# A change to a kernel

A Trainium2 kernel in raw Bass. Each change is traced through the code before it is run; then its result is given, and at the end why.

## The inputs

From the reference program:

~~~python
D_MODEL = 1024
BATCH = 1
SEQ = 512
DEPTH = 1
CHUNK = 64
D_MIX = D_MODEL
HEAD_DIM = 64
D_RWKV = D_MIX // 2
D_SB = D_MIX - D_RWKV
H_RWKV = D_RWKV // HEAD_DIM
H_SB = D_SB // HEAD_DIM
DECAY_LORA = 64
ICLR_LORA = 64
GATE_LORA = 128
VRES_LORA = 32
C_RWKV = 3 * D_RWKV + DECAY_LORA + ICLR_LORA + GATE_LORA
C_IN = C_RWKV + 3 * D_SB
SB_BLOCK = 128
N_EXPERTS = 32
TOP_K = 4
D_FF_EXPERT = D_MODEL
SWIGLU_ALPHA = 1.702
SWIGLU_LIMIT = 7.0
MOE_BLOCK = 128
NORM_EPS = 1e-6
GN_EPS = 1e-5 * HEAD_DIM
L2_EPS = 1e-12
CONV_WIDTH_A = D_MODEL // 2
CONV_K = 3
N_HEADS = 8
N_KV_GROUPS = 2
HEADS_PER_GROUP = N_HEADS // N_KV_GROUPS
ATTN_WIDTH = N_HEADS * HEAD_DIM
KV_WIDTH = N_KV_GROUPS * HEAD_DIM
CMP_BLOCK = 32
CMP_STRIDE = 16
SEL_BLOCK = 64
N_SEL = 16
WINDOW = 512
Q_BLOCK = 128
N_NSA_BRANCH = 3
ROPE_THETA = 10000.0
D_FF = 2816
N_MERGE = 2
EPS = 1e-6
NEG = -1e30
FORCE = 1e9
IN_COLS = sum(SPLIT_SIZES)
_drawn_inputs = setup_inputs
def setup_inputs(seed=0):
    out = dict(first_inputs(seed))
    for name, value in second_inputs(seed + 1).items():
        if name != "x":
            out[name + "_2"] = value
    return out
def setup_inputs(seed=0):
    import zlib
    import numpy as np
    out = dict(_drawn_inputs(seed))
    spreads = {}
    factors = {'norm1_g': 4.444,
     'decay_up': 2.854,
     'iclr_a0': 3.349,
     'k_k': 15.176,
     'lnx_w': 29.619,
     'lnx_b': 28.436,
     'q_norm_g': 6.024,
     'k_norm_g': 8.0,
     'sb_out_g': 18.217,
     'router_b': 15.018,
     'exp_b1': 8.0,
     'exp_b2': 25.41,
     'norm1_g_2': 3.165,
     'q_norm_g_2': 34.812,
     'k_norm_g_2': 34.208,
     'cmp_k_pe_2': 23.743,
     'cmp_v_pe_2': 33.072,
     'norm2_g_2': 15.36,
     'ffn_conv_b_2': 22.551,
     'norm2_g': 4.672}
    for name, (base, spread) in spreads.items():
        noise = np.random.default_rng([zlib.crc32(name.encode()), seed]).standard_normal(out[name].shape)
        drawn = base * np.exp(spread * noise) if base else spread * noise
        out[name] = jnp.asarray(drawn.astype(out[name].dtype))
    for name, factor in factors.items():
        out[name] = (out[name] * factor).astype(out[name].dtype)
    return out
~~~

## The kernel

This version passes the check below. Parts that the changes do not touch are left out, as marked.

~~~python
from contextlib import ExitStack
import numpy as np
import concourse.bass as bass
from concourse import mybir
ALU = mybir.AluOpType
ACT = mybir.ActivationFunctionType
AX = mybir.AxisListType
F32 = mybir.dt.float32
I32 = mybir.dt.int32
U32 = mybir.dt.uint32
BF16 = mybir.dt.bfloat16
P = 128
T = 512
D = 1024
KD = D // P
NT = T // P
HD = 64
NH = 8
EXPERTS = 32
TOP_K = 4
FF = 1024
C_RWKV = 1792
NZ = C_RWKV // P
FF2 = 2816
KF = FF2 // P
N_CMP = 31
CMP_BLOCK, CMP_STRIDE = 32, 16
TURN = float(2 * np.pi)
TURN_PARTS = (6.28125, float(np.float32(0.0019350051879882812)), float(np.float32(2 * np.pi - 6.28125 - 0.0019350051879882812)))
ROUNDER = 1.5 * 2.0 ** 23
PI_LOW = 3.1415925
DECAY_K = float(np.exp(-0.5))
NORM_EPS = 1e-6
GN_EPS = 1e-5 * HD
L2_EPS = 1e-12
NEG = -1e30
MAX_CHUNK = 4096
SLOTS = 6
QT4 = 4
SG = 32
GROUPS = 3
CAP = GROUPS * SG
MAX_PASS = -(-T // CAP)
VEC_COLS = dict(c=KD, norm1_g=KD, norm2_g=KD, ada_b=48, shift_mu=NZ, decay_w0=4, iclr_a0=4, k_k=4, k_a=4, r_k=4,
# ... lines 45 to 53 stand in the diff
    for name, n in cols.items():
        out[name] = at
        at += n
    return out, at
VEC_AT, VEC_N = offsets({**VEC_COLS, **ROW_COLS})
CONST_AT, CONST_N = offsets(CONST_COLS)
def constants():
    c = np.zeros((P, CONST_N), np.float32)
    def put(name, value):
        c[:, CONST_AT[name]:CONST_AT[name] + CONST_COLS[name]] = value
    i = np.arange(P)
    row, col = i[:, None], i[None, :]
    put("ident", row == col)
    put("head_ones", row // HD == col // HD)
    put("ones", 1.0)
    put("neg_tri", -1.0 * (row >= col))
    put("neg_ones", -1.0)
    put("strict", row < col)
    put("incl", row <= col)
    put("incl_too", row <= col)
    put("sb_mask", np.where(row < col, 0.0, NEG))
    r64, c64 = row % HD, i[None, :HD]
    for k in range(6):
        s = 2 ** k
        c[:, CONST_AT["level"] + k * HD:CONST_AT["level"] + (k + 1) * HD] = ((r64 // s) % 2 == 1) & (c64 // s == r64 // s - 1)
    c[:, CONST_AT["level"]:CONST_AT["level"] + HD] = (c64 % 2 == 1) & (r64 == c64 - 1)
    put("eye", r64 == c64)
    put("hsel", np.concatenate([2 * n + row // HD == i[None, :16] for n in range(HEAD_TILES)], 1))
    put("iota", col)
    put("causal", np.where(col <= row, 0.0, NEG))
    end = np.arange(32) * CMP_STRIDE + CMP_BLOCK - 1
    ok = np.stack([end[None, :] <= (row + P * q) for q in range(4)], 1)
    put("cmp_bias", np.where(ok, 0.0, NEG).reshape(P, -1))
    put("cmp_mask", ok.reshape(P, -1))
    put("inv_freq", (np.float32(10000.0) ** (-np.arange(32, dtype=np.float32) / np.float32(32)))[None, :])
    put("expert", np.arange(EXPERTS)[None, :])
    put("token", QT4 * np.concatenate([np.concatenate([i[:, None], np.full((P, 1), t * P - T)], 1) for t in range(NT)], 1))
    put("quarter", row // SG + QT4 * T)
    put("eps", np.array([[NORM_EPS, GN_EPS, 0.0, 0.0]]))
    at = CONST_AT["eps"]
    c[:, at + 2] = np.where(i < NH, 1.0, 1.0 / HD)
    c[:, at + 3] = np.where(i < NH, HD * NORM_EPS, NORM_EPS)
    return c
def head_rows():
    i, m = np.arange(16)[:, None], np.arange(P)[None, :]
    return np.concatenate([i == 2 * n + m // HD for n in range(HEAD_TILES)], 1).astype(np.float32)
class Plan:
    def __init__(self, keys, fixed):
        self.at = {k: i for i, k in enumerate(keys)}
        assert len(self.at) == len(keys)
        self.banks, self.turns, used, free = {}, {}, [0] * 8, 0
        for k in keys:
            if k in fixed:
                b = fixed[k]
            else:
                b, free = free, (free + 1) % 4
            self.banks[k], self.turns[k] = b, used[b]
            used[b] += 1
    def bank(self, key):
        return self.banks[key]
    def turn(self, key):
        return self.turns[key]
def chunk_plan():
    ada = lambda n: ("ada", n)
    win = lambda n: ("win", n)
    return [(ada(0), 2, None), (ada(1), 3, None), (ada(2), 4, None), (ada(3), 5, None), (win("lora"), 0, None), (win("k"), 1, None),
# ... lines 120 to 122 left out
WIN = dict(lora=(1536, [12, 13]), k=(512, [4, 5, 6, 7]), r=(0, [0, 1, 2, 3]), q=(1792, [14, 15, 16, 17]), sk=(2304, [18, 19, 20, 21]),
# ... lines 124 to 149 left out
    before = [[("gu", KF - 5, 3)] * 2, [("gu", KF - 3, 3)] * 2, [("fd", 0, 7), ("fd", 0, 3)], [("fd", 1, 7), ("fd", 1, 3)]]
# ... lines 151 to 181 left out
def program(nc, a, out):
# ... lines 183 to 226 left out
    with ExitStack() as ctx:
# ... lines 228 to 234 left out
        cst = sb("cst", [P, CONST_N])
# ... lines 236 to 244 left out
        def const(name, n=None):
            at = CONST_AT[name]
            return cst[:, at:at + (n or CONST_COLS[name])]
# ... lines 248 to 253 left out
        ident = const("ident")
        ones = const("ones")
        head_ones = const("head_ones")
        eps = lambda j: cst[:, CONST_AT["eps"] + j:CONST_AT["eps"] + j + 1]
        tables_in, x_in, up_in = (sem(n) for n in ("tables_in", "x_in", "up_in"))
# ... lines 259 to 380 left out
        token = small[:, 4:4 + NT].bitcast(BF16).rearrange("p (t i) -> p t i", t=NT)
# ... lines 382 to 466 left out
        before = {}
# ... lines 468 to 493 left out
        def down_w(q, k, f):
            at = MAX_CHUNK + (q % 2) * 2 * HK * 256 + k * HK * 256
            return ring[:, at:at + HK * 256].rearrange("p (k n) -> p k n", n=256)[:, :, f * P:(f + 1) * P]
        def down_sum(q, i):
            n = 4 * (q % 2) + i
            at = MAX_CHUNK + 4 * HK * 256 + n * HK * P if n < 6 else (n - 6) * HK * P
            return ring[:, at:at + HK * P].rearrange("p (k n) -> p k n", n=P)
        def slot2(name, k, width):
            at = place2[name][0] * MAX_CHUNK
            return ring[:, at:at + k * width].rearrange("p (k n) -> p k n", k=k)
        def w_part(m, k, f):
            at = f * 256 + (m % 2) * P
            return slot2(("fi", m // 2), KD, 512)[:, 4 * k:4 * k + 4, at:at + P]
        def gate_w(g, k, f):
            at = (g % 2) * 256 + f * P
            return slot2(("mg", g // 2), KD, 512)[:, 4 * k:4 * k + 4, at:at + P]
        def out_w(g, k, f):
            at = (2 * g + f) * P
            return slot2(("w_o", k), 4, D)[:, :, at:at + P]
        mix_all = A(20, 8).rearrange("p (k t) -> p k t", t=T)
        mix_part = lambda k, t: mix_all[:, 4 * k:4 * k + 4, t * HALF:(t + 1) * HALF]
        mix_sum = lambda i: (A(0, 2), A(2, 2), A(28, 2), A(30, 2))[i].rearrange("p (k t) -> p k t", k=4)
        def loaded2(eng, name):
            eng.wait_ge(slot_in[place2[name][0]], place2[name][1])
        def sb_part(first, kt):
            x, lo = ((0, 0), (1, 0), (2, 0), (1, 384))[kt]
            return bank[first + x][:, lo:lo + T - P * kt]
        def sb_logits(kt):
            return sb_part(2, kt)
        def sb_sums(kt):
            return sb_part(5, kt)
        sb_out = bank[4][:, 256:512]
        def sb_e(h, kt):
            at = (h % 2) * 1280 + (0, 512, 896, 1152)[kt]
            return ring[:, at:at + T - P * kt]
        def sb_w(kt):
            at = 5 * T + (0, 512, 896, 1152)[kt]
            return ring[:, at:at + T - P * kt]
        wo_slot = lambda i: R(24 - 8 * i, 8).rearrange("p (k n) -> p k n", k=4)
        o_tok = R(8, 4).rearrange("p (t n) -> p t n", t=4)
        def recurrence_steps():
            out = [("am", 1, r) for r in (2, 3)]
            for k in range(NT):
                out += [("w", k), ("u", k), ("sy", k)]
                out += [("am", k + 2, r) for r in range(4)] if k + 2 < NT else []
            return out
        def pieces_of(h):
            pieces = ["logits"] * (h + 1 < NH) + ["low", "high"] + ["values"] * (h > 0)
            at = sum(4 - (i == 0) for i in range(h))
            steps = recurrence_steps()
            return [(x, steps[at + n] if at + n < len(steps) else None) for n, x in enumerate(pieces)]
        ACT_DONE = 4 * KD + 5
        def sums_down(q, i):
            return ALL_SUMS + 4 * KF + (((1, 2, 3, 6), (4, 5, 7, 8))[q][i] if q < 2 else 4 * q + i + 1)
        EARLY = 6
        def intra_bank(n, j):
            return bank[5 + j] if n < EARLY and n % 2 else bank[j]
        block = ctx.enter_context(nc.Block())
        def tile_evacuated(eng, key):
            eng.wait_ge(evac[plan.bank(key)], plan.turn(key) + 1)
        @block.sync
        def _(sp):
            sp.dma_start(vec[:, :], a["vecs"]).then_inc(tables_in, 16)
            sp.dma_start(u_pos[:, :], a["positions"]).then_inc(tables_in, 16)
            ada_w = a["ada_w"][0].rearrange("(k p) n -> p k n", p=P)
            w_in = a["w_in"][0].rearrange("(k p) n -> p k n", p=P)
# ... lines 560 to 567 stand in the diff
                if after is not None and kind == "ada" and s == 2 or kind == "win" and type(after) is int:
                    sp.wait_ge(ada_used, after + 1)
                elif after is not None:
                    sp.wait_ge(filled, plan.at[after] + 1)
                lo = 512 * i if kind == "ada" else WIN[i][0]
                width = 256 if i == "lora" else 512
                src = (ada_w if kind == "ada" else w_in)[:, :, lo:lo + width]
                dst = ring[:, s * MAX_CHUNK:s * MAX_CHUNK + KD * width].rearrange("p (k n) -> p k n", k=KD)
                sp.dma_start(dst, src).then_inc(slot_in[s], 16)
                if (kind, i) == ("win", "k"):
                    sp.wait_ge(h_ready, KD)
                    sp.wait_ge(tables_act, 2)
                    sp.wait_ge(up_in, 48)
                    sp.dma_start(head_back, a["head_rows"]).then_inc(up_in, 16)
            w_out = a["w_out"][0].rearrange("(k p) n -> p k n", p=P)
            sp.wait_ge(y_mm, NT)
            sp.wait_ge(s_mm, NT)
            sp.dma_start(wo_slot(0), w_out[:, 0:4, :]).then_inc(wo_in, 16)
            sp.wait_ge(filled, plan.at["yT", NT - 1] + 1)
            sp.wait_ge(wo_in, 16)
            sp.dma_start(wo_slot(1), w_out[:, 4:8, :]).then_inc(wo_in, 16)
            sp.wait_ge(tables_act, 2)
            sp.wait_ge(qkn_ready, HEAD_TILES)
            sp.dma_start(router_w, a["router_w"][0].rearrange("(k p) e -> p k e", p=P)).then_inc(moe_in, 16)
            w1_d = a["exp_w1"][0].rearrange("e (k p) n -> e k p n", p=P)
            w2_d = a["exp_w2"][0].rearrange("e (q p c) n -> e q p (c n)", p=P, c=2)
            sp.wait_ge(filled, plan.at["wo", KD - 1] + 1)
            sp.sem_inc(w1_free, QT4 * KD)
            sp.sem_inc(w2_free, QT4 * KD)
            def load_w1(it, e):
                for k in range(KD):
                    sp.wait_ge(w1_free, it * (QT4 * KD) + QT4 * (k + 1))
                    sp.dma_start(w1_slot(k), w1_d[bass.ds(e, 1), k].rearrange("o p n -> p (o n)")).then_inc(w1_in[k], 16)
            def load_w2(it, e):
                for q in range(QT4):
                    sp.wait_ge(w2_free, it * (QT4 * KD) + QT4 * (2 * q + 2))
                    sp.dma_start(w2_pair(q), w2_d[bass.ds(e, 1), q].rearrange("o p n -> p (o n)")).then_inc(w2_in[q], 16)
            load_w1(0, 0)
            sp.wait_ge(rows_in, 16 * GROUPS)
            load_w2(0, 0)
            sp.wait_ge(lin_ready, 1)
            sp.dma_start(B2, a["exp_b2"][0]).then_inc(moe_in, 16)
            sp.wait_ge(npass_ready, 1)
            passes = sp.value_load(n_pass[0:1, 0:1], min_val=1, max_val=MAX_PASS)
            last = sp.value_load(n_pass[0:1, 1:2], min_val=EXPERTS - 1, max_val=MAX_PASS * EXPERTS - 1)
            load_w1(1, 1)
            with sp.Fori(0, last - 1) as i:
                load_w1(i + 2, (i + 2) % EXPERTS)
                load_w2(i + 1, (i + 1) % EXPERTS)
            load_w2(last, EXPERTS - 1)
            w_in2 = a["w_in_2"][0].rearrange("(k p) n -> p k n", p=P)
            w_fi = a["w_ffn_in_2"][0].rearrange("(k p) n -> p k n", p=P)
            w_fo = a["w_ffn_out_2"][0].rearrange("(k p) n -> p k n", p=P)
            w_a = a["w_a_out_2"][0].rearrange("(k p) n -> p k n", p=P)
            w_b = a["w_b_out_2"][0].rearrange("(k p) n -> p k n", p=P)
            w_o = a["w_o_2"][0].rearrange("(k p) n -> p k n", p=P)
            for r in range(TOP_K):
                sp.wait_ge(yr_last[r], passes * 16)
            for name, _ in chunks2:
                if before[name]:
                    sp.wait_ge(filled, plan.at[before[name]] + 1)
                got = slot_in[place2[name][0]]
                if name == "q2":
                    sp.dma_start(slot2(name, KD, 512), w_in2[:, :, Q2:Q2 + 512]).then_inc(got, 16)
                elif name == "kv2":
                    sp.dma_start(slot2(name, KD, 512), w_in2[:, :, KV2:KV2 + 512]).then_inc(got, 16)
                elif name == "kc":
                    sp.dma_start(slot2(name, KD, 280)[:, :, 0:256], w_in2[:, :, KC:KC + 256]).then_inc(got, 16)
                    sp.dma_start(slot2(name, KD, 280)[:, :, 256:280], w_in2[:, :, G_NSA:G_NSA + 24]).then_inc(got, 16)
                elif name in ("ac", "ax", "ab"):
                    at = {"ac": A_C, "ax": A_X, "ab": A_B}[name]
                    sp.dma_start(slot2(name, KD, 512), w_in2[:, :, at:at + 512]).then_inc(got, 16)
                elif name in ("wa", "wb"):
                    sp.dma_start(slot2(name, 4, D), w_a if name == "wa" else w_b).then_inc(got, 16)
                elif name[0] == "mg":
                    at = G_MERGE + name[1] * 512
                    sp.dma_start(slot2(name, KD, 512), w_in2[:, :, at:at + 512]).then_inc(got, 16)
                elif name[0] == "w_o":
                    sp.dma_start(slot2(name, 4, D), w_o[:, 4 * name[1]:4 * name[1] + 4, :]).then_inc(got, 16)
                elif name[0] == "fi":
                    for i in range(2):
                        at = i * FF2 + name[1] * 256
# ... lines 650 to 717 left out
        def _(act):
# ... lines 719 to 729 left out
            def root(stage):
                if stage != 2:
                    act.wait_ge(ss_done, (1, 2, None, 3)[stage])
                act.activation(rstd, bank[SS_BANK[stage]][:, :], ACT.Sqrt, scale=1.0 / D, bias=eps(0)).then_inc(rs_ready, 1)
# ... lines 734 to 740 left out
            act.wait_ge(x_in, 32)
# ... lines 742 to 800 left out
            act.activation(qkr, bank[b][0:16, :], ACT.Sqrt, scale=eps(2)[0:16], bias=eps(3)[0:16]).then_inc(evac[b], 1)
# ... lines 802 to 816 left out
            for g in range(NT):
                act.activation(XTF[g][HD:P, :, 0:HD], ones[HD:P, None, 0:HD].to_broadcast([HD, NH, HD]), ACT.Copy, scale=0.0)
# ... lines 819 to 855 left out
            for h in range(NH):
                if h == NH - 2:
                    act.wait_ge(var_ready, NT)
                    act.activation(ystd, yvar, ACT.Sqrt, scale=1.0 / HD, bias=eps(1)).then_inc(std_ready, 1)
# ... lines 860 to 869 left out
            act.activation(ostd, ovar, ACT.Sqrt, scale=1.0 / HD, bias=eps(0)).then_inc(std_ready, 1)
# ... lines 871 to 901 left out
            def expert(j, e):
# ... lines 903 to 905 left out
            with act.Fori(0, passes) as j:
                load_b1(0)
                with act.Fori(0, EXPERTS - 1) as e:
                    expert(j, e)
                    act.wait_ge(lin_ready, j * EXPERTS + (e + 2))
                    load_b1(e + 1)
                expert(j, EXPERTS - 1)
# ... lines 913 to 923 left out
            act.activation(nmax[:, 0:48], nmax[:, 0:48], ACT.Sqrt, scale=1.0 / HD, bias=eps(0)).then_inc(qn_rt, 1)
# ... lines 925 to 959 left out
            for i, (g, n) in enumerate(GATE_PRODUCTS):
                if i == 7:
                    act.wait_ge(kc_sq, 1)
                    act.activation(cstat[0:N_CMP, 0:2], cstat[0:N_CMP, 0:2], ACT.Sqrt, scale=1.0 / HD, bias=eps(0)[0:N_CMP]).then_inc(kc_rt, 1)
# ... lines 964 to 1062 left out
        def _(dve):
# ... lines 1064 to 1177 left out
                dve.tensor_tensor(x, x, bank[b][:, 0:HALF], ALU.add).then_inc(evac[b], 1)
            def add_gate(g, n):
                f, lo, kept = {2: (0, 0, 1), 5: (1, HALF, 7), 3: (0, HALF, 6)}[n]
                key = ("mh", g, n)
                dve.wait_ge(filled, plan.at[key] + 1)
                tile_evacuated(dve, ("mh", g, kept))
                x = gate_tile(g, f)[:, lo:lo + HALF]
                dve.tensor_tensor(x, x, bank[plan.bank(key)][:, 0:HALF], ALU.add).then_inc(evac[plan.bank(key)], 1)
            def add_step(g, n):
                if n == 2:
                    add_gate(g, 2)
                elif n == 7:
                    add_gate(g, 5)
                elif n == 3:
                    add_gate(g, 3)
                    if g % GATE_PAIRS + 2 < GATE_PAIRS:
                        sum_gate_w(g + 2)
            def norm_plain(stage, name):
                dve.wait_ge(rs_ready, stage + 1)
                link(dve.reciprocal(rstd, rstd))
                for k in range(KD):
                    dve.scalar_tensor_tensor(out=hT[:, k, :], in0=xT[:, k, :], scalar=col(name, k), in1=rstd,
                                             op0=ALU.mult, op1=ALU.mult).then_inc(h_ready, 1)
            def scale_tiles():
                for k in range(KD):
                    dve.tensor_tensor(hT[:, k, :], xT[:, k, :], rstd, ALU.mult).then_inc(scaled_ready, 1)
            dve.wait_ge(tables_in, 32)
            dve.tensor_scalar(omka, vec[:, VEC_AT["k_a"]:VEC_AT["k_a"] + 4], -1.0, 1.0, ALU.mult, ALU.add)
            dve.tensor_scalar(omu, vec[:, VEC_AT["shift_mu"]:VEC_AT["shift_mu"] + NZ], -1.0, 1.0, ALU.mult, ALU.add)
            dve.wait_ge(tables_act, 1)
            dve.tensor_tensor(cond, sigc, vec[:, VEC_AT["c"]:VEC_AT["c"] + KD], ALU.mult).then_inc(tables_dve, 1)
            dve.wait_ge(tables_dve, 1)
            def angles():
                dve.wait_ge(x_in, 32)
                link(dve.tensor_copy(small[:, 120:124], u_pos[:, :]))
                ang, turns = trig[:, 128:256], trig[:, 256:384]
                for t in range(NT):
                    ins = dve.tensor_scalar(ang[:, t * 32:(t + 1) * 32], const("inv_freq"), small[:, 120 + t:121 + t], None, ALU.mult)
                link(ins)
                link(dve.tensor_scalar(turns, ang, 1.0 / TURN, ROUNDER, ALU.mult, ALU.add))
                link(dve.tensor_scalar(turns, turns, ROUNDER, None, ALU.subtract))
                for part in TURN_PARTS:
                    link(dve.scalar_tensor_tensor(out=ang, in0=turns, scalar=-part, in1=ang, op0=ALU.mult, op1=ALU.add))
                link(dve.tensor_scalar(ang, ang, PI_LOW, -PI_LOW, ALU.min, ALU.max))
                link(dve.tensor_scalar(trig[:, 0:128], ang, TURN / 4, None, ALU.add))
                link(dve.tensor_scalar(turns, trig[:, 0:128], TURN / 2, -TURN, ALU.is_gt, ALU.mult))
                link(dve.tensor_tensor(trig[:, 0:128], trig[:, 0:128], turns, ALU.add))
                dve.tensor_scalar(trig[:, 0:128], trig[:, 0:128], PI_LOW, -PI_LOW, ALU.min, ALU.max).then_inc(tables_dve, 1)
            def ada(n):
                s = slot_of["ada", n]
                dve.wait_ge(slot_in[s], 16 * load_of["ada", n])
                if n >= 2:
                    dve.wait_ge(mod_mm, n - 1)
                w = ring[:, s * MAX_CHUNK:(s + 1) * MAX_CHUNK].rearrange("p (k n) -> p k n", k=KD)
                link(dve.tensor_scalar(acc[n % 2], w[:, 0, :], cond[:, 0:1], None, ALU.mult))
                for k in range(1, KD - 1):
                    link(dve.scalar_tensor_tensor(out=acc[n % 2], in0=w[:, k, :], scalar=cond[:, k:k + 1], in1=acc[n % 2],
                                                  op0=ALU.mult, op1=ALU.add))
                k = KD - 1
                dve.scalar_tensor_tensor(out=acc[n % 2], in0=w[:, k, :], scalar=cond[:, k:k + 1], in1=acc[n % 2],
                                         op0=ALU.mult, op1=ALU.add).then_inc(ada_used, 1)
            def modulation(lo, hi, chunks_done):
                dve.wait_ge(mod_mm, chunks_done)
                link(dve.tensor_tensor(mod[:, lo:hi], bank[5][:, lo:hi], vec[:, VEC_AT["ada_b"] + lo:VEC_AT["ada_b"] + hi], ALU.add))
            ada(0)
            ada(1)
# ... lines 1244 to 1249 stand in the diff
            dve.scalar_tensor_tensor(out=gain[:, :], in0=mod[:, 8:16], scalar=1.0, in1=vec[:, VEC_AT["norm1_g"]:VEC_AT["norm1_g"] + KD],
                                     op0=ALU.add, op1=ALU.mult).then_inc(scaled_ready, 1)
            scale_tiles()
            def shift(m):
                b = plan.bank(("z", m))
                dve.wait_ge(z_scaled, SHIFTED.index(m) + 1)
                dve.scalar_tensor_tensor(out=zs(m)[:, 1:T], in0=bank[b][:, 0:T - 1], scalar=col("shift_mu", m),
                                         in1=zs(m)[:, 1:T], op0=ALU.mult, op1=ALU.add).then_inc(evac[b], 1)
            def key_scale(c):
                tile_evacuated(dve, ("z", 4 + c))
                dve.tensor_scalar(kkT[:, c, :], zs(4 + c), col("k_k", c), None, ALU.mult).then_inc(kk0_ready, 1)
            def key_rate(c):
                tile_evacuated(dve, ("wag", c, 1))
                t = bonus[:, c, :]
                link(dve.tensor_scalar(t, aT[:, c, :], col("k_a", c), omka[:, c:c + 1], ALU.mult, ALU.add))
                link(dve.tensor_tensor(zs(4 + c), zs(4 + c), t, ALU.mult))
            four = lambda x: x.rearrange("p (k t) -> p k t", k=NT)
            def decayed(c):
                key = ("kkb", c)
                dve.wait_ge(filled, plan.at[key] + 1)
                link_evac(dve.tensor_tensor(kkT[:, c, :], kkT[:, c, :], bank[plan.bank(key)][:, :], ALU.mult), key)
            def chunked(c):
                dve.wait_ge(exp_ready, 17 if c == 0 else 4 * (c + 1))
                kk, kr = four(kkT[:, c, :]), four(KR[:, c, 0, :])
                dve.tensor_tensor(kr[:, :, 1:P], kk[:, :, 1:P], E1[:, c, :, 0:P - 1], ALU.mult)
                dve.tensor_tensor(kr[:, :, 0], kk[:, :, 0], start_decay[:, c, :], ALU.mult)
                dve.tensor_tensor(four(KR[:, c, 1, :]), four(zs(c)), E1[:, c, :, :], ALU.mult)
                link(dve.tensor_tensor(aT[:, c, :], aT[:, c, :], kkT[:, c, :], ALU.mult))
                link(dve.tensor_tensor(four(btT[:, c, :]), four(aT[:, c, :]), E2[:, c, :, :], ALU.mult))
                dve.tensor_tensor(ktT[:, c, :], zs(4 + c), ktT[:, c, :], ALU.mult).then_inc(prep_done, 1)
            shift(12)
            shift(13)
            ada(4)
            for c in range(2):
                shift(4 + c)
                key_scale(c)
            ada(5)
            for c in range(2, 4):
                shift(4 + c)
                key_scale(c)
            for c in range(4):
                tile_evacuated(dve, ("wag", c, 0))
                for k in range(NT):
                    ins = dve.tensor_tensor_scan(E1[:, c, k, :], ones, sigw[:, c, k * P:(k + 1) * P], 0.0, ALU.mult, ALU.add)
            link(ins)
            dve.tensor_scalar(mids, E1[:, :, :, 63], DECAY_K, None, ALU.mult)
            dve.tensor_scalar(nmids, E1[:, :, :, 63], -DECAY_K, None, ALU.mult).then_inc(mid_ready, 1)
            for c in range(4):
                key_rate(c)
            shift(0)
            ada(6)
            shift(1)
            shift(2)
            shift(3)
            for c in range(4):
                tile_evacuated(dve, ("z", c))
                dve.scalar_tensor_tensor(out=bonus[:, c, :], in0=zs(c), scalar=col("r_k", c), in1=zs(4 + c),
                                         op0=ALU.mult, op1=ALU.mult).then_inc(rk_ready, 1)
            tile_evacuated(dve, ("kk",))
            link(dve.tensor_scalar(kkr, kkr, L2_EPS, None, ALU.max))
            dve.reciprocal(kkr, kkr).then_inc(inverse_ready, 1)
            ada(7)
            ada(8)
            for c in range(4):
                decayed(c)
            for c in range(4):
# ... lines 1316 to 1342 left out
            all_heads = lambda name, at=0, n=NH: cst[:, None, CONST_AT[name] + at:CONST_AT[name] + at + HD].to_broadcast([P, n, HD])
            for g in range(NT):
                dve.wait_ge(inv_mm, 2 * g + 2)
                for j in range(2):
                    src = bank[2 * g + j][:, :].rearrange("p (c n) -> p c n", c=4)
                    for half in range(2):
                        ps = slice(half * HD, half * HD + HD)
                        mask = const("strict")[ps, None, ps].to_broadcast([HD, 4, HD])
# ... lines 1351 to 1391 left out
            mask3 = cst[:, CONST_AT["strict"]:CONST_AT["strict"] + 3 * P]
# ... lines 1393 to 1434 left out
            def softplus(h):
                for kt in range(NT):
# ... lines 1437 to 1439 left out
                    dve.tensor_tensor(e[:, 0:P], e[:, 0:P], const("strict"), ALU.mult).then_inc(sp_ready, 1)
            def mask_sums(h):
                dve.wait_ge(r_mm, NT * (h + 1))
                for kt in range(NT):
                    diag = sb_sums(kt)[:, 0:P]
                    dve.tensor_tensor(diag, diag, const("sb_mask"), ALU.add).then_inc(r_masked, 1)
# ... lines 1446 to 1512 left out
            every = const("expert")[:, None, :].to_broadcast([P, NT, EXPERTS])
# ... lines 1514 to 1519 left out
            link_to(dve.tensor_copy(token.rearrange("p t i -> p (t i)"), const("token")), route_ready)
# ... lines 1521 to 1540 left out
            link(dve.tensor_scalar(GTMP[:, 0:MAX_PASS - 1], const("iota", MAX_PASS)[:, 1:MAX_PASS], float(CAP), NPF[:, 0:1], ALU.mult, ALU.is_lt))
# ... lines 1542 to 1557 left out
            def mark_slots(j, n):
                dve.wait_ge(idx_mm, j * LOOKS + n + 1)
                for t in range(NT):
                    dve.tensor_scalar(OH[:, t, :].rearrange("p (q s) -> p q s", q=QT4), const("iota", SG)[:, None, :].to_broadcast([P, QT4, SG]), SLOT_IN[:, t, bass.ds(n, 1)], None, ALU.is_equal)
                    ins = dve.scalar_tensor_tensor(out=OH_ID[:, t, :, :], in0=const("iota", GROUPS)[:, :, None].to_broadcast([P, GROUPS, 2]),
                                                   scalar=SLOT_GROUP[:, t, bass.ds(n, 1)], op0=ALU.is_equal, op1=ALU.mult,
                                                   in1=token[:, t, None, :].to_broadcast([P, GROUPS, 2]))
# ... lines 1565 to 1576 left out
            def look_up(j, n):
# ... lines 1578 to 1582 left out
                dve.tensor_scalar(slot_token, slot_f, const("quarter"), None, ALU.add).then_inc(idx_sb, 1)
# ... lines 1584 to 1611 left out
            with dve.Fori(0, passes) as j:
# ... lines 1613 to 1624 left out
                for t in range(NT):
                    for r in range(TOP_K):
                        ins = dve.scalar_tensor_tensor(out=picks[:, t * TOP_K + r, :], in0=const("expert"), scalar=TOPF[:, t, r:r + 1],
# ... lines 1628 to 1753 left out
            def masked_scores(t):
                sc = hk(crow[t % 2])
                bias = const("cmp_bias")[:, t * 32:t * 32 + N_CMP]
# ... lines 1757 to 1765 left out
            def gated_weights(t):
                sc = hk(crow[t % 2])
                ok = const("cmp_mask")[:, t * 32:t * 32 + N_CMP]
# ... lines 1769 to 1791 left out
            def maxima(p):
                t = p // 8
                dve.wait_ge(s2_mm, 2 * p + 2)
                for g in range(2):
                    u = unit(p, g)
                    s = bank[2 + g]
                    link(dve.tensor_tensor(s[:, t * P:(t + 1) * P], s[:, t * P:(t + 1) * P], const("causal"), ALU.add))
# ... lines 1799 to 1918 left out
                key = ("fd", q, n)
                b = plan.bank(key)
                f, t, after = {1: (0, 0, None), 2: (0, 0, 1), 6: (0, 1, None), 3: (0, 1, 6), 5: (1, 1, None), 7: (1, 1, 5), 4: (1, 0, None)}[n]
                if after:
                    tile_evacuated(dve, ("fd", q, after))
                dve.wait_ge(filled, plan.at[key] + 1)
                x = xT[:, 2 * q + f, t * HALF:(t + 1) * HALF]
                dve.tensor_tensor(x, x, bank[b][:, 0:HALF], ALU.add).then_inc(evac[b], 1)
            sum_act(0)
            add_down(0, 1)
            sum_act(1)
            sum_down(0, 0)
            sum_down(0, 1)
            sum_down(0, 2)
            sum_act(2)
            add_down(1, 1)
            add_down(0, 2)
            add_down(1, 2)
            add_down(0, 6)
            sum_down(1, 0)
            sum_down(1, 1)
            sum_act(3)
            add_down(0, 5)
            add_down(0, 7)
            sum_down(0, 3)
            add_down(1, 6)
            sum_down(1, 2)
            sum_down(1, 3)
            for q, n in half_products(KD // 2)[8:]:
                add_down(q, n)
                if (q, n) in ((1, 7), (2, 5)):
                    for i in range(4):
                        sum_down(q + 1, i)
        @block.tensor
        def _(pe):
            mm = pe.matmul
            def turn(key, parts, rows=P):
                b = plan.bank(key)
                pe.wait_ge(evac[b], plan.turn(key))
                for c, x in enumerate(parts):
                    ins = pe.transpose(bank[b][0:rows, c * P:(c + 1) * P], x, ident)
                ins.then_inc(filled, 1)
            def fill(key, parts, cols=T, tiles_from=None):
                b = plan.bank(key)
                if plan.turn(key):
                    pe.wait_ge(evac[b], plan.turn(key))
                dst = bank[b][:, 0:cols]
                for i, (l, r) in enumerate(parts):
                    if tiles_from is not None:
                        pe.wait_ge(h_ready, tiles_from + i + 1)
                    ins = mm(dst, l, r, start=(i == 0), stop=(i == len(parts) - 1))
                ins.then_inc(filled, 1)
            def sum_square(stage, k):
                pe.wait_ge(sq_ready, (0, 1, None, 2)[stage] * KD + k + 1)
                ins = mm(bank[SS_BANK[stage]][:, :], ones, hT[:, k, :], start=(k == 0), stop=(k == KD - 1))
                if k == KD - 1:
                    ins.then_inc(ss_done, 1)
            def sum_mod(n):
                pe.wait_ge(ada_used, n + 1)
                for j in range(4):
                    ins = mm(bank[5][:, 4 * n + j:4 * n + j + 1], acc[n % 2][:, j * P:(j + 1) * P], ones[:, 0:1], start=True, stop=True)
                ins.then_inc(mod_mm, 1)
            pe.wait_ge(x_in, 32)
            sum_mod(0)
            sum_mod(1)
            for k in range(KD):
# ... lines 1985 to 1990 stand in the diff
            def win(name, width=512):
                at = slot_of["win", name] * MAX_CHUNK
                return ring[:, at:at + KD * width].rearrange("p (k n) -> p k n", k=KD)
            def z_tile(name, j):
                w = win(name, 256 if name == "lora" else 512)
                if j == 0:
                    loaded(name)
                fill(("z", WIN[name][1][j]), [(w[:, k, j * P:(j + 1) * P], hT[:, k, :]) for k in range(KD)],
                     tiles_from=0 if (name, j) == ("lora", 0) else None)
            def v_tile(t):
                if t == 0:
                    loaded("sv")
                    pe.wait_ge(qk2_ready, HEAD_TILES)
                fill(("v", t), [(hT[:, k, t * P:(t + 1) * P], win("sv")[:, k, :]) for k in range(KD)])
            def gates(c):
                cs = slice(c * P, (c + 1) * P)
                if c == 0:
                    pe.wait_ge(up_in, 48)
                    pe.wait_ge(gates_lo, 2)
                fill(("wag", c, 0), [(up_wa[0:64, cs], zs(12)[0:64, :])])
                fill(("wag", c, 1), [(up_wa[64:128, cs], zs(12)[64:128, :])])
                fill(("wag", c, 2), [(up_g[:, cs], zs(13))])
            def key_sums():
                b = plan.bank(("kk",))
                pe.wait_ge(evac[b], plan.turn(("kk",)))
                for c in range(4):
                    pe.wait_ge(kk2_ready, c + 1)
                    ins = mm(bank[b][0:16, :], const("hsel")[:, 16 * c:16 * c + 16], nrm[:, c, :], start=(c == 0), stop=(c == 3))
                ins.then_inc(filled, 1)
            def head_sum(i):
                b = plan.bank(("sbn",))
                if i == 0:
                    pe.wait_ge(evac[b], plan.turn(("sbn",)))
                pe.wait_ge(qk2_ready, i + 1)
                ins = mm(bank[b][0:16, :], const("hsel")[:, 16 * i:16 * i + 16], qk_sq(i), start=(i == 0), stop=(i == HEAD_TILES - 1))
                if i == HEAD_TILES - 1:
                    ins.then_inc(filled, 1)
            def turn_tokens(k, j):
                ks = slice(k * P, (k + 1) * P)
                turn(("tok", k, j), [(zs(8 + c), ktT[:, c, :], btT[:, c, :])[j][:, ks] for c in range(4)])
            def head_scales(first):
                pe.wait_ge(inverse_ready, 2)
                for i in range(first, first + 4):
                    fill(("sbb", i), [(head_back[:, i * P:(i + 1) * P], qkr)])
            z_tile("lora", 0)
            z_tile("lora", 1)
            z_tile("k", 0)
            z_tile("k", 1)
            gates(0)
            gates(1)
            sum_mod(4)
            z_tile("k", 2)
            z_tile("k", 3)
            gates(2)
            gates(3)
            z_tile("r", 0)
            sum_mod(5)
            z_tile("r", 1)
            z_tile("r", 2)
            key_sums()
            sum_mod(6)
            z_tile("r", 3)
            z_tile("q", 0)
            for c in range(4):
                pe.wait_ge(rk_ready, c + 1)
                fill(("rk", c), [(head_ones, bonus[:, c, :])])
            z_tile("q", 1)
            head_sum(0)
            pe.wait_ge(up_in, 64)
            pe.wait_ge(inverse_ready, 1)
            for c in range(4):
                fill(("kkb", c), [(head_back[:, c * P:(c + 1) * P], kkr)])
            sum_mod(7)
            z_tile("q", 2)
            head_sum(1)
            sum_mod(8)
            z_tile("q", 3)
            head_sum(2)
            for j in range(4):
                z_tile("sk", j)
                head_sum(3 + j)
            sum_mod(9)
            z_tile("v", 0)
            head_sum(7)
            for j in range(1, 4):
                z_tile("v", j)
                pe.wait_ge(prep_done, 4)
                turn_tokens(j - 1, 1)
                turn_tokens(j - 1, 2)
            sum_mod(10)
            v_tile(0)
            turn_tokens(3, 1)
            turn_tokens(3, 2)
            v_tile(1)
            head_scales(0)
            v_tile(2)
            head_scales(4)
            sum_mod(11)
            v_tile(3)
            for k in range(NT):
                tile_evacuated(pe, ("z", 8 + k))
            for k in range(NT):
                turn_tokens(k, 0)
            for b in (0, 1, 2, 3):
                pe.wait_ge(evac[b], sum(plan.banks[x] == b for x in projection_keys()))
            for i in range(5, HEAD_TILES):
                tile_evacuated(pe, ("sbb", i))
            pe.wait_ge(s_sb, 1)
            for g in range(NT):
                ks = slice(g * P, (g + 1) * P)
                for c in range(4):
                    for j in range(2):
                        hp = slice(HD * j, HD * j + HD)
                        ins = mm(bank[2 * g + j][:, c * P:(c + 1) * P], btT[hp, c, ks], KR[hp, c, 0, ks], start=True, stop=True)
                        if c == 3:
                            ins.then_inc(inv_mm, 1)
            def small_products(dst, left, right, signal):
                for h in range(NH):
                    for half in range(2):
                        ps = slice(HD * half, HD * half + HD)
                        ins = mm(dst[ps, h * HD:(h + 1) * HD], left[ps, h, :], right[ps, h, :], start=True, stop=True)
                        if h == NH - 1:
                            ins.then_inc(signal, 1)
            eye = const("eye")[:, None, :].to_broadcast([P, NH, HD])
            for lv in range(6):
                if lv:
                    for g in range(NT):
                        pe.wait_ge(x_sb, (lv - 1) * NT + g + 1)
                        small_products(bank[2 * g], LOW[g], X[g], t1_mm)
                for g in range(NT):
                    n = lv * NT + g
                    pe.wait_ge(t1_sb, NT + n + 1)
                    if lv == 0:
                        pe.wait_ge(inv_sb, g + 1)
                    else:
                        pe.wait_ge(xt_sb, n - NT + 1)
                        small_products(bank[2 * g], XT[g], T1[g], xn_mm)
                    small_products(bank[2 * g + 1], T1[g], XT[g] if lv else eye, xt_mm)
            for g in range(NT):
# ... lines 2130 to 2223 left out
            def sums(h, kts):
                pe.wait_ge(sp_ready, h * NT + NT)
                for kt in kts:
                    dst = sb_sums(kt)
                    ins = mm(dst, const("neg_tri"), sb_e(h, kt), start=False, stop=True, skip_group_check=True)
                    for k2 in range(kt + 1, NT):
                        ins = mm(dst[:, (k2 - kt) * P:], const("neg_ones"), sb_e(h, k2), start=False, stop=True, skip_group_check=True)
# ... lines 2231 to 2311 left out
            for t in range(NT):
                fill(("pos", t), [(ones, SEL[:, i, :]) for i in range(t)] + [(const("strict"), SEL[:, t, :])], cols=EXPERTS)
            fill(("cnt",), [(ones, SEL[:, t, :]) for t in range(NT)], cols=EXPERTS)
# ... lines 2315 to 2317 left out
            for t in range(NT):
                ins = pe.transpose(bank[b][0:EXPERTS, t * P:(t + 1) * P], GATE[:, t, :], ident)
# ... lines 2320 to 2360 left out
            with pe.Fori(0, passes) as j:
# ... lines 2362 to 2376 left out
                for t in range(NT):
                    pe.wait_ge(sum_ready, j * NT + (t + 1))
                    total = YR[t * TOP_K]
                    for m in range(KD):
                        ins = mm(bank[m][:, t * P:(t + 1) * P], total[:, m * P:(m + 1) * P], ident, start=False, stop=True,
# ... lines 2382 to 2384 left out
                for k in range(KD):
                    pe.wait_ge(sq2_ready, j * KD + (k + 1))
                    ins = mm(bank[SS_BANK[2]][:, :], ones, square2[:, k, :], start=(k == 0), stop=(k == KD - 1))
# ... lines 2388 to 2454 left out
            pe.transpose(bank[b][:, 0:N_CMP], kcn, ident[0:N_CMP, 0:N_CMP]).then_inc(filled, 1)
# ... lines 2456 to 2499 left out
            def turn_weights(p):
                t = p // 8
                pe.wait_ge(p_ready, 2 * p + 2)
                for g in range(2):
                    if p:
                        pe.wait_ge(pt_sb, 2 * p - 1 + g)
                    for k in range(t + 1):
                        ins = pe.transpose(bank[4 + g][:, k * P:(k + 1) * P], Pb(p, g)[:, k * P:(k + 1) * P], ident)
# ... lines 2508 to 2672 left out
def kernel(**inputs):
# ... lines 2674 to 2680 left out
    v = dict(c=cols(i["c"]), norm1_g=cols(i["norm1_g"]), norm2_g=cols(i["norm2_g"]), ada_b=cols(i["ada_b"]),
# ... lines 2682 to 2690 left out
    arrays = dict(vecs=vecs, consts=constants(),
# ... lines 2692 to 2704 left out
~~~

## The check

Each version is built for the chip and then run in the instruction-level simulator with its race detector on. The run must end, and the outputs must be finite and agree with the reference within bounds. A version can fail by a data race, a semaphore race, a deadlock, NaN or inf, wrong values, a read of memory that it has not written, or a refusal by the build. The simulator fills memory that was never written with NaN and refuses most reads of bytes that still belong to an earlier tile. The race detector takes semaphore waits and drains, with what follows from them, as order. Queue order serves between TensorE's matmuls and transposes, except in the row-tile case below; on another engine it does not order a compute instruction's write after an earlier compute instruction's read, whatever the distance. It also counts as data races, when nothing orders them, two engines on one PSUM bank and 32-partition quadrant, reads included; two matmuls from different row tiles of one tiling mode into one bank and quadrant; and two Pool instructions in which different Q7 cores both read or both write the same 16 partitions, the cores being counted from each operand's start partition. A wait on an engine's compute instruction covers its earlier compute instructions. Most reads of SBUF or PSUM bytes last written under another tensor's name are refused, padding included.

## Change 1, to the kernel above

~~~diff
--- before.py
+++ after.py
@@ -45,9 +45,10 @@
                 lnx_w=4, lnx_b=4, sb_out_g=4, q_norm_g=1, k_norm_g=1, norm1_g_2=KD, norm2_g_2=KD,
                 conv_a_w_2=12, ffn_conv_w_2=3 * KF, ffn_conv_b_2=KF, cmp_k_pe_2=CMP_BLOCK, cmp_v_pe_2=CMP_BLOCK)
 ROW_COLS = dict(router_b=EXPERTS, q_norm_g_2=HD, k_norm_g_2=3 * HD)
-CONST_COLS = dict(ident=P, head_ones=P, ones=P, neg_tri=P, neg_ones=P, strict=P, incl=P, incl_too=P, sb_mask=P,
+CONST_COLS = dict(ones=P, inv_freq=32, eps=4, ident=P, head_ones=P, neg_tri=P, neg_ones=P, strict=P, incl=P, incl_too=P, sb_mask=P,
                   level=6 * HD, eye=HD, hsel=P,
-                  iota=P, causal=P, cmp_bias=4 * 32, cmp_mask=4 * 32, inv_freq=32, expert=EXPERTS, token=2 * NT, quarter=1, eps=4)
+                  iota=P, causal=P, cmp_bias=4 * 32, cmp_mask=4 * 32, expert=EXPERTS, token=2 * NT, quarter=1)
+CONST_FIRST = P + 32 + 4
 HEAD_TILES = 8
 def offsets(cols):
     at, out = 0, {}
@@ -560,8 +561,9 @@
             for (kind, i), s, after in loads:
                 if (kind, i) == ("ada", 2):
                     sp.dma_start(xT[:, :, :], a["xT"]).then_inc(x_in, 16)
-                    sp.dma_start(cst[:, :], a["consts"]).then_inc(x_in, 16)
+                    sp.dma_start(cst[:, 0:CONST_FIRST], a["consts"][:, 0:CONST_FIRST]).then_inc(x_in, 16)
                 elif (kind, i) == ("win", "lora"):
+                    sp.dma_start(cst[:, CONST_FIRST:], a["consts"][:, CONST_FIRST:]).then_inc(x_in, 16)
                     sp.dma_start(up_wa[0:64, :], a["decay_up"][0]).then_inc(up_in, 16)
                     sp.dma_start(up_wa[64:128, :], a["iclr_up"][0]).then_inc(up_in, 16)
                     sp.dma_start(up_g, a["gate_up"][0]).then_inc(up_in, 16)
@@ -1244,6 +1246,7 @@
             angles()
             ada(2)
             ada(3)
+            dve.wait_ge(x_in, 48)
             dve.wait_ge(rs_ready, 1)
             link(dve.reciprocal(rstd, rstd))
             modulation(0, 16, 4)
@@ -1985,6 +1988,7 @@
                 sum_square(0, k)
             sum_mod(2)
             sum_mod(3)
+            pe.wait_ge(x_in, 48)
             def loaded(name):
                 s = slot_of["win", name]
                 pe.wait_ge(slot_in[s], 16 * load_of["win", name])
~~~

### Trace

1. The hunks, in order.
 - `CONST_COLS` is reordered so that `ones`, `inv_freq` and `eps` come first, and `CONST_FIRST = P + 32 + 4` = 164 is new.
 - On `sync`, the single `cst` DMA is cut: columns 0:164 go before `ada` 2, and columns 164: go before `win lora`. Each adds 16 to `x_in`, whose total rises from 32 to 48.
 - The Vector engine gains `dve.wait_ge(x_in, 48)` after `ada(3)`.
 - TensorE gains `pe.wait_ge(x_in, 48)` after `sum_mod(3)`.

2. Does the new layout agree with the split column? `offsets` walks the dict in order: `ones` at 0, `inv_freq` at 128, `eps` at 160, `ident` at 164. `CONST_FIRST` equals 164, so the two slices meet exactly and cover all `CONST_N` columns. The total width is unchanged, because the same entries are present once each.

3. Does anything rely on neighbouring constants? `mask3 = cst[:, CONST_AT["strict"]:CONST_AT["strict"] + 3 * P]` needs `strict`, `incl`, `incl_too` in a row, and they remain so. `level` is indexed from its own start. `constants()` patches `eps` through `CONST_AT["eps"]`, and the lambda `eps` reads the same place. The host array and the tile follow the same table.

4. Which constants are read before any wait for 48? The Vector engine in `angles()` waits `x_in >= 32` and reads `const("inv_freq")`, in the first part. TensorE waits 32, then `sum_mod` reads `ones[:, 0:1]` and `sum_square` reads `ones`. ACT waits 32, and `root` reads `eps(0)`. All lie in columns 0:164. These readers therefore depend on 32 meaning "xT and the first constants have landed".

5. Does 32 still mean that? The producers on `sync` are, in issue order:
 - `xT`, +16
 - `cst[:, 0:164]`, +16
 - the `ada` 2 chunk, on `slot_in[4]`
 - the `ada` 3 chunk, on `slot_in[5]`
 - `cst[:, 164:]`, +16 on `x_in`

 The possible separators are the two `wait_ge` branches in the loop, which need `after is not None`. The printed plan gives `(ada(2), 4, None), (ada(3), 5, None), (win("lora"), 0, None)`. Neither branch fires for these entries, and the third DMA is issued in front of its own entry's branch anyway. No printed `sync` wait stands on `x_in`.

6. Run the count by hand. All three DMAs have 128 partitions, so each can run over 16 SDMA engines, each engine posting +1 when its own share has landed. One possible state is xT at 12, first constants at 12, rest of constants at 8: the sum is 32. `pe.wait_ge(x_in, 32)`, `dve.wait_ge(x_in, 32)` and `act.wait_ge(x_in, 32)` all pass, though four engines' shares of `xT` are missing. The Trainium skill's DMA page says exactly this: two in-flight DMAs on one semaphore let the later one's early completions fill the earlier one's count, and completion is not FIFO per issuing engine.

7. Could queue order on `sync` rescue it? All three leave from one queue, yet data descriptors may finish writing out of order and the 16 engines are unordered with each other. Time spent on the two `ada` chunks in between is likely but is no order. In the earlier version 32 was the full total, so only one set of increments could meet the wait; now 32 is a partial count out of 48 with nothing separating them.

8. How does the same kernel treat a fourth load on `up_in`? It issues `sp.wait_ge(up_in, 48)` before `dma_start(head_back, ...)`, which makes 48 unambiguous for `gates`. The split `cst` load has no counterpart such as a wait for 32 ahead of the third increment.

9. Are the new 48 waits sound? 48 is the full total, so both are exact. On the Vector engine it precedes later const readers such as `strict`; on TensorE it precedes `hsel`, `head_ones` and `ident`. Nothing the `sync` queue must do before its third increment needs these engines, so no cycle arises. The early ACT lines 742 to 800 are left out, so whether ACT reads the later constants there is unknown; the printed ones read `eps` and `ones`.

10. Space does not grow, and the sliced DMAs have 128 partitions with contiguous last dims, which is legal. The first fault met is the trio of 32 waits from step 6. It is structural, since the third increment is unordered with those waits on every schedule. A data race on `xT` or `cst[:, 0:164]` would be its consequence, and the ambiguous wait is its root. The forecast is a semaphore race on `x_in`.

Verdict before the run: it fails with a semaphore race (chance of passing: 5 in 100).

### Result

The version failed with a semaphore race.

~~~text
SemaphoreRace: DVE (I-2205) waits for semaphore $101 x_in >= 32, which can be met by SP (I-56) (incremented it to 16), SP (I-57) (incremented it to 32) and also by SP (I-57) (incremented it to 32), SP (I-60) (incremented it to 48): on hardware the wait may pass after either.
~~~

## Trying a fix

Steps 5 and 6 found this fault. I-56 is the `xT` load, I-57 `cst[:, 0:CONST_FIRST]` and I-60 `cst[:, CONST_FIRST:]`; DVE I-2205 is the wait for 32 in `angles()`. A `sync` wait for 32 before I-60 orders its increment, the repair step 8 suggests.

~~~diff
--- before.py
+++ after.py
@@ -564,4 +564,5 @@
                     sp.dma_start(cst[:, 0:CONST_FIRST], a["consts"][:, 0:CONST_FIRST]).then_inc(x_in, 16)
                 elif (kind, i) == ("win", "lora"):
+                    sp.wait_ge(x_in, 32)
                     sp.dma_start(cst[:, CONST_FIRST:], a["consts"][:, CONST_FIRST:]).then_inc(x_in, 16)
                     sp.dma_start(up_wa[0:64, :], a["decay_up"][0]).then_inc(up_in, 16)
~~~

The third increment now follows both increments that every wait for 32 counts, so 32 is unambiguous on all engines, and 48 stays the full total. The new wait depends only on two loads already issued, so it adds no cycle and no space. The remaining risk is a left-out reader of a late constant that a wait for 48 does not cover; the printed readers are covered. Chance of passing: 90 in 100.

The patched version passed the check.

The run confirms that the added `sync` wait cures the fault, with the 48 waits unchanged, though the patched version was not run on a chip. The patch gives up overlap: the rest of the constants and every later `sync` load now wait until `xT` and the first constants have landed. A separate semaphore for the second half, with the waits for 48 changed to 16 on it, would keep that overlap but was not run.

## Why change 1 failed

An increment beyond a wait's count is safe if it is ordered after the wait, or after the increments that the wait counted. The rule is the checker's; the DMA page's account of a shared semaphore agrees. Before the change the waits for 32 asked for the full total, which protected them.

A chip can read wrong data: the page reports stale data on trn2, and here `xT` or the first constants could be read before they land (not run).

The trace in hindsight. Steps 5 to 7 decided it, and they hold: nothing separates the three increments, and step 6's 12 + 12 + 8 recounts to 32. Its 16-way spread of `xT` rests partly on shapes that are not printed, but the message needs only whole increments. Step 8 already pointed at the cure. The clean run of the patched version shows no race in the ACT lines that step 9 left open; it does not show which constants they read. No second fault appeared.

To carry over. When one DMA load is split in two, recount every wait on its semaphore: a threshold that used to be the full total becomes a partial one, and it is ambiguous if the new increment is ordered neither after the wait nor after the increments that the wait counts. Order the new load after one of these, move it to another semaphore and recount every threshold there, or raise the partial thresholds to the new full total.
